# A change to a kernel

A Trainium2 kernel in Tile. Each change is traced through the code before it is run; then its result is given, and at the end why.

## The inputs

From the reference program:

~~~python
D_MODEL = 1024
BATCH = 1
SEQ = 256
DEPTH = 2
DEC_BATCH = 1
DEC_SEQ = 256
PAST_LEN = 128
GRID_W = 64
HEAD_DIM = 64
A_HEADS = D_MODEL // 256
A_V_DIM = 2 * HEAD_DIM
A_WIDTH = A_HEADS * A_V_DIM
B_HEADS = D_MODEL // 128
B_WIDTH = B_HEADS * HEAD_DIM
AB_IN = 3 * A_WIDTH + 3 * B_WIDTH
C_HEADS = D_MODEL // HEAD_DIM
C_KV_HEADS = C_HEADS // 4
C_GROUP = C_HEADS // C_KV_HEADS
C_IN = (C_HEADS + 2 * C_KV_HEADS) * HEAD_DIM
ROPE_AXIS_DIM = HEAD_DIM // 2
ROPE_THETA = 10000.0
NA_ROWS_MAX = 8
NA_COLS = 16
Q_BLOCK = 128
D_FF = 2816
NORM_EPS = 1e-6
N_EVEN = (DEPTH + 1) // 2
N_ODD = DEPTH // 2
kernel_name = 'hybrid_diff_na_axial_gqa_macaron_encoder'
_drawn_inputs = setup_inputs
def setup_inputs(seed: int = 0) -> dict:
    key = jax.random.key(seed)
    keys = jax.random.split(key, 32)
    def nrm(i, shape, scale):
        return scale * jax.random.normal(keys[i], shape, jnp.float32)
    def gain(i, shape):
        return 1.0 + 0.02 * jax.random.normal(keys[i], shape, jnp.float32)
    return {
        'x_prompt': nrm(0, (BATCH, SEQ, D_MODEL), 1.0),
        'x_sample': nrm(1, (DEC_BATCH, DEC_SEQ, D_MODEL), 1.0),
        'ffn1_norm': gain(2, (DEPTH, D_MODEL)),
        'ffn1_w_gate': nrm(3, (DEPTH, D_MODEL, D_FF), D_MODEL ** -0.5),
        'ffn1_w_up': nrm(4, (DEPTH, D_MODEL, D_FF), D_MODEL ** -0.5),
        'ffn1_w_down': nrm(5, (DEPTH, D_FF, D_MODEL), D_FF ** -0.5),
        'mix_norm': gain(6, (DEPTH, D_MODEL)),
        'ab_w_in': nrm(7, (N_EVEN, D_MODEL, AB_IN), D_MODEL ** -0.5),
        'ab_w_out': nrm(8, (N_EVEN, A_WIDTH + B_WIDTH, D_MODEL), (A_WIDTH + B_WIDTH) ** -0.5),
        'a_q_norm': gain(9, (N_EVEN, HEAD_DIM)),
        'a_k_norm': gain(10, (N_EVEN, HEAD_DIM)),
        'a_lambda_q1': nrm(11, (N_EVEN, HEAD_DIM), 0.1),
        'a_lambda_k1': nrm(12, (N_EVEN, HEAD_DIM), 0.1),
        'a_lambda_q2': nrm(13, (N_EVEN, HEAD_DIM), 0.1),
        'a_lambda_k2': nrm(14, (N_EVEN, HEAD_DIM), 0.1),
        'a_sub_norm': gain(15, (N_EVEN, A_V_DIM)),
        'b_q_norm': gain(16, (N_EVEN, HEAD_DIM)),
        'b_k_norm': gain(17, (N_EVEN, HEAD_DIM)),
        'b_rpb': nrm(18, (N_EVEN, B_HEADS, 2 * NA_ROWS_MAX - 1, 2 * NA_COLS - 1), 0.1),
        'c_w_in': nrm(19, (N_ODD, D_MODEL, C_IN), D_MODEL ** -0.5),
        'c_w_out': nrm(20, (N_ODD, C_HEADS * HEAD_DIM, D_MODEL), (C_HEADS * HEAD_DIM) ** -0.5),
        'c_q_norm': gain(21, (N_ODD, HEAD_DIM)),
        'c_k_norm': gain(22, (N_ODD, HEAD_DIM)),
        'ffn2_norm': gain(23, (DEPTH, D_MODEL)),
        'ffn2_w_gate': nrm(24, (DEPTH, D_MODEL, D_FF), D_MODEL ** -0.5),
        'ffn2_w_up': nrm(25, (DEPTH, D_MODEL, D_FF), D_MODEL ** -0.5),
        'ffn2_w_down': nrm(26, (DEPTH, D_FF, D_MODEL), D_FF ** -0.5),
        'final_norm': gain(27, (DEPTH, D_MODEL)),
    }
def setup_inputs(seed=0):
    import zlib
    import numpy as np
    out = dict(_drawn_inputs(seed))
    spreads = {}
    factors = {'ffn1_norm': 3.925,
     'mix_norm': 2.742,
     'a_q_norm': 4.968,
     'a_k_norm': 4.824,
     'a_lambda_k2': 2.714,
     'a_sub_norm': 5.149,
     'b_q_norm': 8.0,
     'b_k_norm': 8.0,
     'b_rpb': 4.661,
     'c_q_norm': 8.0,
     'c_k_norm': 8.0,
     'ffn2_norm': 5.307}
    for name, (base, spread) in spreads.items():
        noise = np.random.default_rng([zlib.crc32(name.encode()), seed]).standard_normal(out[name].shape)
        drawn = base * np.exp(spread * noise) if base else spread * noise
        out[name] = __import__('jax').numpy.asarray(drawn.astype(out[name].dtype))
    for name, factor in factors.items():
        out[name] = (out[name] * factor).astype(out[name].dtype)
    return out
~~~

## The kernel

This version passes the check below. Parts that the changes do not touch are left out, as marked.

~~~python
import math
from contextlib import ExitStack
import concourse.bass as bass
import concourse.tile as tile
from concourse import mybir
from concourse._compat import with_exitstack
F32 = mybir.dt.float32
F32R = mybir.dt.float32r
AF = mybir.ActivationFunctionType
ALU = mybir.AluOpType
AX = mybir.AxisListType
PSUM = bass.MemoryType.PSUM
P = 128
D = 1024
KC = D // P
T = 512
DFF = 2816
NFC = DFF // P
NH = 2
HF = NFC // NH
EPS = 1e-6
LAMBDA_INIT = 0.8 - 0.6 * math.exp(-0.3 * 0)
STAGES = 6
CST = {}
# ... lines 25 to 29 left out
NCST = _n
NPER = CST["lam"][0]
class WeightStream:
    def __init__(self, nc, raw_pool, pool, pieces):
        self.nc = nc
        self.raw_pool = raw_pool
        self.pool = pool
        self.pieces = pieces
        self.raw = {}
        self.ready = {}
        self.n_dma = 0
        self.n_split = 0
        self.n_use = 0
    def load_to(self, i):
        while self.n_dma <= min(i, len(self.pieces) - 1):
            src = self.pieces[self.n_dma]
            n = src.shape[1]
            t = self.raw_pool.tile([P, 2048], F32, tag="raw", name=f"raw{self.n_dma}")
            self.nc.sync.dma_start(t[:, :n], src)
            self.raw[self.n_dma] = (t, n)
            self.n_dma += 1
    def split_to(self, i):
        while self.n_split <= min(i, len(self.pieces) - 1):
            k = self.n_split
            self.load_to(k)
            t, n = self.raw.pop(k)
            hi = self.pool.tile([P, 2048], F32R, tag="wh", name=f"wh{k}")
            lo = self.pool.tile([P, 2048], F32R, tag="wl", name=f"wl{k}")
            self.nc.scalar.activation(hi[:, :n], t[:, :n], AF.Copy)
            self.nc.vector.tensor_tensor(lo[:, :n], t[:, :n], hi[:, :n].bitcast(F32), ALU.subtract)
            self.ready[k] = (hi, lo)
            self.n_split += 1
    def next(self, ahead=2):
        i = self.n_use
        self.n_use += 1
        self.split_to(i + ahead)
        self.load_to(i + ahead + 2)
        return self.ready.pop(i)
@with_exitstack
def hybrid_trunk_kernel(ctx, tc, x, cst, wgu1, wd1, wgu2, wd2, win_ab, wout_ab, win_c, wout_c, ali, nab, y):
    nc = tc.nc
    V, A, G, PE = nc.vector, nc.scalar, nc.gpsimd, nc.tensor
    per = ctx.enter_context(tc.tile_pool(name="per", bufs=1))
    rawp = ctx.enter_context(tc.tile_pool(name="rawp", bufs=2))
    wp = ctx.enter_context(tc.tile_pool(name="wp", bufs=3))
    sm = ctx.enter_context(tc.tile_pool(name="sm", bufs=4))
    acc_p = ctx.enter_context(tc.tile_pool(name="acc_p", bufs=3, space=PSUM))
    sc_p = ctx.enter_context(tc.tile_pool(name="sc_p", bufs=2, space=PSUM))
    tr_p = ctx.enter_context(tc.tile_pool(name="tr_p", bufs=2, space=PSUM))
    pv_p = ctx.enter_context(tc.tile_pool(name="pv_p", bufs=1, space=PSUM))
    ctx.enter_context(tc.manual_schedule())
    def acc(name):
        return acc_p.tile([P, T], F32, tag="acc", name=name)
    def trp(name):
        return tr_p.tile([P, T], F32, tag="tr", name=name)
    def small(w, name):
        return sm.tile([P, 8], F32, tag=name, name=name)[:, :w]
    pieces = []
    for l in range(2):
        for h in range(NH):
            pieces += [wgu1[l, h * HF + f] for f in range(HF)]
            pieces += [wd1[l, h, d] for d in range(KC)]
        if l == 0:
            pieces += [win_ab[i] for i in range(12)] + [wout_ab[i] for i in range(4)]
        else:
            pieces += [win_c[i] for i in range(6)] + [wout_c[i] for i in range(4)]
        for h in range(NH):
            pieces += [wgu2[l, h * HF + f] for f in range(HF)]
            pieces += [wd2[l, h, d] for d in range(KC)]
    ws = WeightStream(nc, rawp, wp, pieces)
    cs = per.tile([P, NPER], F32, name="cs")
    nc.sync.dma_start(cs, cst[:, :NPER])
    X = per.tile([P, KC, T], F32, name="X")
    for c in range(KC):
        nc.sync.dma_start(X[:, c, :], x[c])
    ws.load_to(1)
    def C(name, a=0, b=None):
        o, w = CST[name]
        return cs[:, o + a:o + (w if b is None else b)]
    ident = C("ident")
    def gain(norm, l, c):
        j = (norm * 2 + l) * KC + c
        return C("gain", j, j + 1)
    ones = per.tile([P, P], F32, name="ones")
    V.memset(ones, 1.0)
    mhalf = per.tile([P, 16], F32, name="mhalf")
    V.memset(mhalf, -0.5)
    def pow_rsqrt(out, var):
        G.tensor_tensor(out, var, mhalf[:, :out.shape[1]], ALU.pow)
    class Norm:
        def __init__(self, gains, finals=None):
            self.gains = gains
            self.finals = finals
        def feed(self, c):
            if c == 0:
                self.hi = per.tile([P, KC, T], F32R, tag="xh", name="xh")
                self.lo = per.tile([P, KC, T], F32R, tag="xl", name="xl")
                self.sums = [per.tile([P, T], F32, tag=f"sum{i}", name=f"sum{i}")
                             for i in range(1 if self.finals is None else 2)]
            g = self.gains[c]
            A.activation(self.hi[:, c], X[:, c], AF.Identity, scale=g)
            V.scalar_tensor_tensor(self.lo[:, c], in0=X[:, c], scalar=g, in1=self.hi[:, c].bitcast(F32),
                                   op0=ALU.mult, op1=ALU.subtract)
            for i, s in enumerate(self.sums):
                sc = 1.0 if i == 0 else self.finals[c]
                if c == 0:
                    A.activation(s, X[:, c], AF.Square, scale=sc)
                else:
                    q = per.tile([P, T], F32, tag="sq", name="sq")
                    A.activation(q, X[:, c], AF.Square, scale=sc)
                    V.tensor_tensor(s, s, q, ALU.add)
        def stats(self):
            ps = pv_p.tile([P, T], F32, tag="pv", name="stat")
            n = len(self.sums)
            for i, s in enumerate(self.sums):
                for j in range(4):
                    PE.matmul(ps[:, 4 * i + j:4 * i + j + 1], lhsT=s[:, j * P:(j + 1) * P], rhs=ones[:, 0:1],
                              start=True, stop=True)
            m = small(4, "m")
            V.tensor_scalar(m, ps[:, 0:4], 1.0 / D, EPS, op0=ALU.mult, op1=ALU.add)
            self.r = per.tile([P, 4], F32, tag="r", name="r")
            pow_rsqrt(self.r, m)
            self.s = self.r
            if n == 2:
# ... lines 154 to 161 left out
                self.s = per.tile([P, 4], F32, tag="s", name="s")
                V.tensor_tensor(self.s, q2, self.r, ALU.mult)
        def spread(self, r, pool, tag):
            dg = per.tile([P, 4, P], F32, tag="sq", name="dg")
            V.tensor_tensor(dg, ident.unsqueeze(1).to_broadcast([P, 4, P]),
                            r.unsqueeze(2).to_broadcast([P, 4, P]), ALU.mult)
            ps = pv_p.tile([P, T], F32, tag="pv", name="bc")
            PE.matmul(ps, lhsT=ones, rhs=dg.rearrange("p a b -> p (a b)"), start=True, stop=True)
            out = pool.tile([P, T], F32, tag=tag, name=tag, bufs=1)
            V.tensor_copy(out, ps)
            return out
    def product(ps, terms, first=True, last=True):
        n = len(terms)
        for i, (wh, wl, xh, xl) in enumerate(terms):
            PE.matmul(ps, lhsT=wh, rhs=xh, start=(first and i == 0), stop=False)
            PE.matmul(ps, lhsT=wh, rhs=xl, start=False, stop=False)
            PE.matmul(ps, lhsT=wl, rhs=xh, start=False, stop=(last and i == n - 1))
    def product_t(ps, terms, first=True, last=True):
        n = len(terms)
        for i, (xh, xl, wh, wl) in enumerate(terms):
            PE.matmul(ps, lhsT=xh, rhs=wh, start=(first and i == 0), stop=False)
            PE.matmul(ps, lhsT=xh, rhs=wl, start=False, stop=False)
            PE.matmul(ps, lhsT=xl, rhs=wh, start=False, stop=(last and i == n - 1))
    def ffn(norm, nxt, boundary=None):
        with tc.tile_pool(name="ffn", bufs=2, reuse_waits="tile") as fp:
            S = None
            for h in range(NH):
                acts = []
                for f in range(HF):
                    wh, wl = ws.next()
                    wh = wh.rearrange("p (g k f) -> p g k f", g=2, k=KC)
                    wl = wl.rearrange("p (g k f) -> p g k f", g=2, k=KC)
                    pss = []
                    for g in range(2):
                        ps = acc("gu")
                        product(ps, [(wh[:, g, k], wl[:, g, k], norm.hi[:, k], norm.lo[:, k]) for k in range(KC)])
                        pss.append(ps)
                        if h == 0 and f == 0 and g == 0:
                            norm.stats()
                    if h == 0 and f == 0:
                        S = norm.spread(norm.s, fp, "S")
                    gs = fp.tile([P, T], F32, tag="gs", name="gs")
                    V.tensor_tensor(gs, pss[0], S, ALU.mult)
                    sg = fp.tile([P, T], F32, tag="sg", name="sg")
                    A.activation(sg, gs, AF.Silu)
                    us = fp.tile([P, T], F32, tag="us", name="us")
                    V.tensor_tensor(us, pss[1], S, ALU.mult)
                    a32 = fp.tile([P, T], F32, tag="a32", name="a32")
                    V.tensor_tensor(a32, sg, us, ALU.mult)
                    ah = fp.tile([P, T], F32R, tag="ah", name="ah", bufs=HF + 3)
                    al = fp.tile([P, T], F32R, tag="al", name="al", bufs=HF + 3)
                    A.activation(ah, a32, AF.Copy)
                    V.tensor_tensor(al, a32, ah.bitcast(F32), ALU.subtract)
                    acts.append((ah, al))
                    if boundary is not None and h == 0:
                        if f == 1:
                            R = norm.spread(norm.r, fp, "R")
# ... lines 219 to 222 left out
                for d in range(KC):
                    wh, wl = ws.next()
                    wh = wh[:, :HF * P].rearrange("p (f d) -> p f d", f=HF)
                    wl = wl[:, :HF * P].rearrange("p (f d) -> p f d", f=HF)
# ... lines 227 to 231 left out
    class Interleave:
        def __init__(self, **buffers):
            self.now = 0.0
            self.free = buffers
            self.tasks = []
        def take(self, name):
            self.free[name] -= 1
            assert self.free[name] >= 0, name
        def give(self, name):
            self.free[name] += 1
        def add(self, gen):
            t = [gen, 0.0, None]
            if self.run(t):
                self.tasks.append(t)
        def run(self, t):
            r = next(t[0], None)
            if r is None:
                return False
            t[1], t[2] = self.now + r[0], r[1]
            return True
        def ready(self, t):
            return t[1] <= self.now and self.can(t)
        def can(self, t):
            if callable(t[2]):
                return t[2]()
            return t[2] is None or self.free[t[2]] > 0
        def step(self, force=False):
            for t in self.tasks:
                if self.ready(t):
                    break
            else:
                able = [t for t in self.tasks if self.can(t)]
                if not force or not able:
                    assert not force, "no task can run"
                    return False
                t = min(able, key=lambda t: t[1])
                self.now = max(self.now, t[1])
            if not self.run(t):
                self.tasks.remove(t)
            return True
        def need(self, name):
            while self.free[name] <= 0:
                self.step(True)
        def spent(self, us):
            self.now += us
    def in_proj_group(norm, w, req, stats, il):
        wh, wl = w
        wh = wh.rearrange("p (k n) -> p k n", k=KC)
        wl = wl.rearrange("p (k n) -> p k n", k=KC)
        ps = acc("ip")
        for j in range(2):
            t = 2 * req + j
            cols = slice(t * P, (t + 1) * P)
            for k in range(KC):
                product_t(ps[:, j * 256:(j + 1) * 256], [(norm.hi[:, k, cols], norm.lo[:, k, cols], wh[:, k], wl[:, k])],
                          k == 0, k == KC - 1)
                if k % 4 == 3:
                    il.spent(1.3)
                    if not (j == 1 and k == KC - 1):
                        il.step()
        if stats:
            norm.stats()
        return ps
    def out_proj(merged, nxt, il, korder):
        class Out:
            def __init__(self, d, w):
                self.d = d
                self.w = [a.rearrange("p (d k n) -> p d k n", d=2, k=KC) for a in w]
                self.ps = None
                self.left = list(korder)
            def some(self, n):
                done = 0
                while done < n and self.left and merged.ready(self.left[0]):
                    k = self.left.pop(0)
                    if self.ps is None:
                        self.ps = acc("op")
                    wh, wl = self.w
                    j = self.d % 2
                    product(self.ps, [(wh[:, j, k], wl[:, j, k], merged.hi[:, k], merged.lo[:, k])],
                            k == korder[0], not self.left)
                    il.spent(0.65)
                    done += 1
                if done and not self.left:
                    V.tensor_tensor(X[:, self.d], self.ps, X[:, self.d], ALU.add)
                    nxt.feed(self.d)
                return done
        w0 = ws.next()
        w1 = ws.next(1)
        outs = [Out(0, w0), Out(1, w0), Out(2, w1)]
        while il.tasks:
            if not il.step():
                for o in outs:
                    if o.some(2):
                        break
                else:
                    il.step(True)
        for i, o in enumerate(outs):
            o.some(KC)
            if i == 1:
                ws.split_to(ws.n_use + 1)
        Out(3, w1).some(KC)
        for dp in range(2, 4):
            w = ws.next()
            for j in range(2):
                Out(2 * dp + j, w).some(KC)
    class Merged:
        def __init__(self, pool, il):
            self.il = il
            self.hi = pool.tile([P, KC, T], F32R, name="mh", bufs=1)
            self.lo = pool.tile([P, KC, T], F32R, name="ml", bufs=1)
            self.at = {}
        def ready(self, c):
            t = max(self.at.get((c, r), 1e9) for r in range(2))
            return t < 1e9 and (not self.il.tasks or t + 3.0 <= self.il.now)
        def put(self, c, req, ps, scale=None):
            cols = slice(req * 256, (req + 1) * 256)
            self.at[c, req] = self.il.now
            h, l = self.hi[:, c, cols], self.lo[:, c, cols]
            if scale is None:
                A.activation(h, ps, AF.Copy)
                V.tensor_tensor(l, ps, h.bitcast(F32), ALU.subtract)
            else:
                A.activation(h, ps, AF.Identity, scale=scale)
                V.scalar_tensor_tensor(l, in0=ps, scalar=scale, in1=h.bitcast(F32), op0=ALU.mult, op1=ALU.subtract)
    def scores(il, qT, kT, pool, bias):
        sc = [sc_p.tile([P, T], F32, tag="sc", name="sc") for _ in range(2)]
        for qt in range(2):
            for j in range(2):
                PE.matmul(sc[j][:, qt * 256:(qt + 1) * 256], lhsT=qT[64 * j:64 * j + 64, qt * P:(qt + 1) * P],
                          rhs=kT[64 * j:64 * j + 64, :], start=True, stop=True)
        il.take("e")
        il.spent(1.7)
        e = pool.tile([P, 2, 2, 256], F32, tag="e", name="e")
        nm = small(4, "nm")
        sums = small(4, "sums")
        for j in range(2):
            if bias is None:
                V.tensor_reduce(nm[:, 2 * j:2 * j + 2], sc[j].rearrange("p (a k) -> p a k", a=2), AX.X,
                                ALU.max, negate=True)
            for qt in range(2):
                i = 2 * j + qt
                s = sc[j][:, qt * 256:(qt + 1) * 256]
                if bias is None:
                    A.activation(e[:, j, qt], s, AF.Exp, bias=nm[:, i:i + 1], accum_out=sums[:, i:i + 1])
                else:
                    V.tensor_tensor_reduce(e[:, j, qt], s, bias(j, qt), -1.0, 3.0e38, op0=ALU.add, op1=ALU.min,
                                           accum_out=nm[:, i:i + 1])
                    A.activation(e[:, j, qt], e[:, j, qt], AF.Exp, bias=nm[:, i:i + 1], scale=-1.0,
                                 accum_out=sums[:, i:i + 1])
        rec = small(4, "rec")
        V.reciprocal(rec, sums)
        return e, rec
    def transpose_probs(p, pool):
        tp = trp("pt")
        for kt in range(2):
            for qt in range(2):
                PE.transpose(tp[:, kt * 256 + qt * P:kt * 256 + (qt + 1) * P], p[:, qt, kt * P:(kt + 1) * P], ident)
        return tp
    def pair_unit(il, e, rec, pool, pt_bufs, values, put):
        for j in range(2):
            for qt in range(2):
                i = 2 * j + qt
                V.tensor_scalar(e[:, j, qt], e[:, j, qt], rec[:, i:i + 1], None, op0=ALU.mult)
        yield 7.0, "PT2"
        pts = []
        il.take("PT2")
        for j in range(2):
            tp = transpose_probs(e[:, j], pool)
            pt = pool.tile([P, 2, 256], F32, tag="PT", name="PT", bufs=pt_bufs)
            if j == 0:
                A.activation(pt.rearrange("p a b -> p (a b)"), tp, AF.Copy)
            else:
                V.tensor_copy(pt.rearrange("p a b -> p (a b)"), tp)
            pts.append(pt)
        il.give("e")
        il.spent(0.9)
        yield 3.0, None
        pv = pv_p.tile([P, T], F32, tag="pv", name="pv")
        for kt in range(2):
            for j in range(2):
                PE.matmul(pv[64 * j:64 * j + 64, :256], lhsT=values(kt, j), rhs=pts[j][:, kt], start=(kt == 0),
                          stop=(kt == 1), skip_group_check=True)
        il.give("PT2")
        il.spent(0.9)
        put(pv[:, :256])
    def mixer_ab(norm, nxt):
        with tc.tile_pool(name="ab", bufs=2, reuse_waits="tile") as ap:
            il = Interleave(T=2, qkT=3, e=2, PT=8, PT2=4, o=2)
            merged = Merged(ap, il)
            V_ = {}
            tabs = {}
            lamc = ap.tile([P, 256], F32, name="lamc", bufs=1)
            nc.sync.dma_start(lamc, cst[:, NPER:NPER + 256])
            lamp = ap.tile([P, 2, 64], F32, name="lamp", bufs=1)
            lamv = lamc.rearrange("p (a b d) -> p a b d", a=2, b=2)
            V.tensor_tensor(lamp, lamv[:, :, 0], lamv[:, :, 1], ALU.mult)
            lams = ap.tile([P, 2], F32, name="lams", bufs=1)
            V.tensor_reduce(lams, lamp, AX.X, ALU.add)
            lame = ap.tile([P, 2], F32, name="lame", bufs=1)
            A.activation(lame, lams, AF.Exp)
            coef = ap.tile([P, 4], F32, name="coef", bufs=1)
            V.memset(coef, 1.0)
            nl = ap.tile([P, 1], F32, name="nl", bufs=1)
            V.tensor_tensor(nl, lame[:, 1:2], lame[:, 0:1], ALU.subtract)
            for i in (2, 3):
                V.tensor_scalar(coef[:, i:i + 1], nl, 1.0, -LAMBDA_INIT, op0=ALU.mult, op1=ALU.add)
            asub = ap.tile([P, 1], F32, name="asub", bufs=1)
            V.tensor_scalar(asub, C("asub"), 1.0 - LAMBDA_INIT, None, op0=ALU.mult)
            qk = ap.tile([P, 4], F32, name="qkg", bufs=1)
# ... lines 441 to 443 left out
            def load_tab(key, src):
                t = ap.tile([P, 2, 256], F32, tag="tab", name="tab", bufs=4)
                nc.sync.dma_start(t, src)
                tabs[key] = t
            def v_group(ps, req, half, name):
                if name not in V_:
                    V_[name] = ap.tile([P, 4, 512], F32, tag="V", name=name, bufs=1)
                for j in range(2):
                    t = 2 * req + j
                    A.activation(V_[name][:, t, half * 256:(half + 1) * 256], ps[:, j * 256:(j + 1) * 256],
                                 AF.Identity, scale=norm.r[:, t:t + 1])
            def qk_prepare(ps, req, gq, unit):
                il.take("T")
                tt = ap.tile([P, 512], F32, tag="T", name="T")
                for j in range(2):
# ... lines 459 to 461 left out
                sq = per.tile([P, T], F32, tag="sq", name="tsq")
                A.activation(sq, tt, AF.Square)
                ss = small(8, "ss")
                V.tensor_reduce(ss, sq.rearrange("p (a d) -> p a d", d=64), AX.X, ALU.add)
                ms = small(8, "ms")
                V.tensor_scalar(ms, ss, 1.0 / 64, EPS, op0=ALU.mult, op1=ALU.add)
                rs = small(8, "rs")
                pow_rsqrt(rs, ms)
                V.tensor_tensor(tt.rearrange("p (a d) -> p a d", d=64), tt.rearrange("p (a d) -> p a d", d=64),
                                rs.unsqueeze(2).to_broadcast([P, 8, 64]), ALU.mult)
                yield 7.0, "qkT"
                il.take("qkT")
                tp = trp("qkt")
                for j in range(2):
                    for b in range(2):
                        PE.transpose(tp[:, b * 256 + j * P:b * 256 + (j + 1) * P],
                                     tt[:, j * 256 + b * P:j * 256 + (b + 1) * P], ident)
                qkT = ap.tile([P, 2, 256], F32, tag="qkT", name="qkT", bufs=3)
                for b in range(2):
                    A.activation(qkT[:, b], tp[:, b * 256:(b + 1) * 256], AF.Identity, scale=qk[:, gq + b:gq + b + 1])
                il.give("T")
                il.spent(0.45)
                yield 2.5, "e"
                yield from unit(qkT, req)
            def na_unit(hp):
                def run(qkT, req):
                    e, rec = scores(il, qkT[:, 0], qkT[:, 1], ap, lambda j, qt: tabs["n", 2 * hp + j][:, qt])
                    il.give("qkT")
                    yield from pair_unit(
                        il, e, rec, ap, 8,
                        lambda kt, j: V_["vb"][:, 2 * req + kt, (2 * hp + j) * 64:(2 * hp + j + 1) * 64],
                        lambda ps: merged.put(4 + hp, req, ps))
                return run
            def diff_unit(h):
                def run(qkT, req):
                    e, rec = scores(il, qkT[:, 0], qkT[:, 1], ap, lambda j, qt: tabs["d", h][:, qt])
                    il.give("qkT")
                    cf = small(4, "cf")
                    V.tensor_tensor(cf, rec, coef, ALU.mult)
                    for qt in range(2):
                        V.tensor_scalar(e[:, 1, qt], e[:, 1, qt], cf[:, 2 + qt:3 + qt], None, op0=ALU.mult)
                        V.scalar_tensor_tensor(e[:, 0, qt], in0=e[:, 0, qt], scalar=cf[:, qt:qt + 1],
                                               in1=e[:, 1, qt], op0=ALU.mult, op1=ALU.add)
                    yield 7.0, "PT"
                    il.take("PT")
                    tp = transpose_probs(e[:, 0], ap)
                    pt = ap.tile([P, 2, 256], F32, tag="PT", name="PT", bufs=8)
                    A.activation(pt.rearrange("p a b -> p (a b)"), tp, AF.Copy)
                    il.give("e")
                    il.spent(0.45)
                    yield 3.0, lambda: va_done.get(req, 1e9) + 2.0 <= il.now and il.free["o"] > 0
                    il.take("o")
                    pv = pv_p.tile([P, T], F32, tag="pv", name="pv")
                    for qt in range(2):
                        for kt in range(2):
                            PE.matmul(pv[:, qt * P:(qt + 1) * P], lhsT=pt[:, kt, qt * P:(qt + 1) * P],
                                      rhs=V_["va"][:, 2 * req + kt, h * P:(h + 1) * P],
                                      start=(kt == 0), stop=(kt == 1))
                    il.give("PT")
                    il.spent(1.0)
                    ss = small(2, "oss")
                    o = ap.tile([P, 2, P], F32, tag="o", name="o", bufs=2)
                    for qt in range(2):
                        A.activation(o[:, qt], pv[:, qt * P:(qt + 1) * P], AF.Square, accum_out=ss[:, qt:qt + 1])
                    ms = small(2, "oms")
                    V.tensor_scalar(ms, ss, 1.0 / P, EPS, op0=ALU.mult, op1=ALU.add)
                    rs = small(2, "ors")
                    pow_rsqrt(rs, ms)
                    for qt in range(2):
                        V.tensor_scalar(o[:, qt], pv[:, qt * P:(qt + 1) * P], rs[:, qt:qt + 1], None, op0=ALU.mult)
                    yield 5.0, None
                    tp = trp("ot")
                    for qt in range(2):
                        PE.transpose(tp[:, qt * P:(qt + 1) * P], o[:, qt], ident)
                    il.give("o")
                    il.spent(0.25)
                    merged.put(h, req, tp[:, :256], asub)
                return run
            va_done = {}
            for i in range(12):
                if i == 0:
                    load_tab(("n", 0), nab[0])
                    load_tab(("n", 1), nab[1])
                if 2 <= i < 5:
                    load_tab(("n", 2 * (i - 1)), nab[2 * (i - 1)])
                    load_tab(("n", 2 * (i - 1) + 1), nab[2 * (i - 1) + 1])
                if 5 <= i < 9:
                    load_tab(("d", i - 5), ali[i - 5])
                w = ws.next()
                for req in range(2):
                    ps = in_proj_group(norm, w, req, i == 0 and req == 0, il)
                    if i < 2:
                        v_group(ps, req, i, "vb")
                    elif i < 10:
                        il.need("T")
                        unit, g = (na_unit(i - 2), 2) if i < 6 else (diff_unit(i - 6), 0)
                        il.add(qk_prepare(ps, req, g, unit))
                    else:
                        v_group(ps, req, i - 10, "va")
                        if i == 11:
                            va_done[req] = il.now
                    il.step()
            out_proj(merged, nxt, il, [4, 5, 6, 7, 0, 1, 2, 3])
    def mixer_c(norm, nxt):
        with tc.tile_pool(name="cc", bufs=2, reuse_waits="tile") as ap:
            il = Interleave(T=2, qT=4, e=2, PT2=2)
            merged = Merged(ap, il)
            vt = ap.tile([P, 4, 256], F32, name="cv", bufs=1)
            kT = ap.tile([P, 4, T], F32, name="kT", bufs=1)
            rope = {}
            o0, o1 = CST["cq"][0], NCST
            ropec = ap.tile([P, o1 - o0], F32, name="ropec", bufs=1)
            nc.sync.dma_start(ropec, cst[:, o0:o1])
            def RC(name):
                o, w = CST[name]
                return ropec[:, o - o0:o - o0 + w]
            for nm in ("cq", "ck"):
                rc = ap.tile([P, 2, 64], F32, name=nm + "c", bufs=1)
                rsn = ap.tile([P, 2, 64], F32, name=nm + "s", bufs=1)
# ... lines 581 to 585 left out
            def roped(ps, req, nm):
                tt = ap.tile([P, 512], F32, tag="T", name="T")
# ... lines 588 to 591 left out
                sq = per.tile([P, T], F32, tag="sq", name="tsq")
# ... lines 593 to 600 left out
                a = ap.tile([P, 512], F32, tag="ra", name="ra")
                b = ap.tile([P, 512], F32, tag="rb", name="rb", bufs=1)
# ... lines 603 to 613 left out
            def k_prepare(ps, req):
                il.take("e")
                a, rs = roped(ps, req, "ck")
                kd = ap.tile([P, 2, 4, 2, 64], F32, tag="e", name="kd")
                for j in range(2):
                    for s in range(2):
                        V.tensor_tensor(kd[:, j, :, s], a[:, j * 256:(j + 1) * 256].rearrange("p (h d) -> p h d", d=64),
                                        rs[:, 4 * j:4 * j + 4].unsqueeze(2).to_broadcast([P, 4, 64]), ALU.mult)
                yield 9.0, None
                il.spent(0.9)
                for half in range(2):
                    tp = trp("kt")
                    for g in range(2):
                        for j in range(2):
                            PE.transpose(tp[:, g * 256 + j * P:g * 256 + (j + 1) * P],
                                         kd[:, j, 2 * half + g].rearrange("p s d -> p (s d)"), ident)
                    A.activation(kT[:, 2 * half:2 * half + 2, req * 256:(req + 1) * 256],
                                 tp.rearrange("p (g q) -> p g q", g=2), AF.Copy)
                il.give("e")
            def q_prepare(ps, req, kv):
                il.take("T")
                a, rs = roped(ps, req, "cq")
                av = a.rearrange("p (h d) -> p h d", d=64)
                V.tensor_tensor(av, av, rs.unsqueeze(2).to_broadcast([P, 8, 64]), ALU.mult)
                yield 9.0, "qT"
                il.take("qT")
                il.spent(0.45)
                tp = trp("qt")
                for b in range(2):
                    for j in range(2):
                        PE.transpose(tp[:, b * 256 + j * P:b * 256 + (j + 1) * P],
                                     a[:, j * 256 + b * P:j * 256 + (b + 1) * P], ident)
                qT = ap.tile([P, 2, 256], F32, tag="qT", name="qT", bufs=4)
                A.activation(qT.rearrange("p a b -> p (a b)"), tp, AF.Copy, scale=0.125)
                il.give("T")
                yield 2.5, "e"
                il.add(unit(qT, 0, req, kv))
                yield 1.0, "e"
                yield from unit(qT, 1, req, kv)
            def unit(qT, b, req, kv):
                e, rec = scores(il, qT[:, b], kT[:, kv, req * 256:(req + 1) * 256], ap, None)
                if b == 1:
                    il.give("qT")
                yield from pair_unit(il, e, rec, ap, 4,
                                     lambda kt, j: vt[:, 2 * req + kt, kv * 64:(kv + 1) * 64],
                                     lambda ps: merged.put(2 * kv + b, req, ps))
            for i in range(6):
                w = ws.next()
                for req in range(2):
                    ps = in_proj_group(norm, w, req, i == 0 and req == 0, il)
                    if i == 0:
                        il.need("e")
                        il.add(k_prepare(ps, req))
                    elif i == 1:
# ... lines 668 to 676 left out
    def gains(norm, l):
        return [gain(norm, l, c) for c in range(KC)]
    def finish(norm):
        norm.stats()
        R = norm.spread(norm.r, per, "sum0")
        for c in range(KC):
            V.scalar_tensor_tensor(X[:, c], in0=X[:, c], scalar=gain(3, 1, c), in1=R, op0=ALU.mult, op1=ALU.mult)
            nc.sync.dma_start(y[c], X[:, c])
    comb = per.tile([P, KC], F32, name="comb")
# ... lines 686 to 714 left out
def kernel(**inputs):
    import numpy as np
    import concourse.bacc as bacc
    from concourse.bass_utils import run_bass_kernel_spmd
    f32 = np.float32
    a = {k: np.asarray(v) for k, v in inputs.items()}
    con = np.ascontiguousarray
    x = con(np.concatenate([a["x_prompt"][0], a["x_sample"][0]], 0).T).reshape(KC, P, T)
    def gate_up(g, u):
        w = np.stack([g, u], 1).reshape(2, 2, KC, P, NFC, P)
        return con(w.transpose(0, 4, 3, 1, 2, 5)).reshape(2, NFC, P, 2 * KC * P)
    def down(w):
        w = w.reshape(2, NH, HF, P, KC, P)
        return con(w.transpose(0, 1, 4, 3, 2, 5)).reshape(2, NH, KC, P, HF * P)
    def in_proj(w, cols):
        w = w[:, cols].reshape(KC, P, -1, 256)
        return con(w.transpose(2, 1, 0, 3)).reshape(-1, P, KC * 256)
    def out_proj(w):
        w = w.reshape(KC, P, 4, 2, P)
        return con(w.transpose(2, 1, 3, 0, 4)).reshape(4, P, 2 * KC * P)
# ... lines 735 to 749 left out
    row, col = pos // 64, pos % 64
# ... lines 751 to 759 left out
    cos = np.tile(np.cos(ang).astype(f32).reshape(256, 1, 32), (1, 2, 1)).reshape(256, 64)
    sn = np.sin(ang).astype(f32).reshape(256, 32)
    sin = np.concatenate([-sn, sn], 1)
    def tok(t):
        return con(t.reshape(2, P, 64).transpose(1, 0, 2)).reshape(P, 128)
    def rows(v):
        return np.broadcast_to(v[None, :], (P, v.shape[0]))
# ... lines 767 to 769 left out
    parts = {
# ... lines 771 to 773 left out
        "qk": np.stack([np.tile(a[k][0], 2) for k in ("a_q_norm", "a_k_norm", "b_q_norm", "b_k_norm")], 1),
# ... lines 775 to 788 left out
    args = [nc.dram_tensor(k, v.shape, F32, kind="ExternalInput").ap() for k, v in arrays.items()]
    args.append(nc.dram_tensor("y", (KC, P, T), F32, kind="ExternalOutput").ap())
# ... lines 791 to 796 left out
~~~

## The check

Each version is built for the chip and then run in the instruction-level simulator with its race detector on. The run must end, and the outputs must be finite and agree with the reference within bounds. A version can fail by a data race, a semaphore race, a deadlock, NaN or inf, wrong values, a read of memory that it has not written, or a refusal by the build. The simulator fills memory that was never written with NaN and refuses most reads of bytes that still belong to an earlier tile. Tile gives a tile its slot at its first write; tiles of one tag take their slots in the order in which the code first writes them, while other ready work may be reordered; a deadlock over slots is found when the kernel is built.

## Change 1, to the kernel above

~~~diff
--- before.py
+++ after.py
@@ -40,6 +40,7 @@
         self.n_dma = 0
         self.n_split = 0
         self.n_use = 0
+        self.col = 0
     def load_to(self, i):
         while self.n_dma <= min(i, len(self.pieces) - 1):
             src = self.pieces[self.n_dma]
@@ -48,22 +49,34 @@
             self.nc.sync.dma_start(t[:, :n], src)
             self.raw[self.n_dma] = (t, n)
             self.n_dma += 1
-    def split_to(self, i):
-        while self.n_split <= min(i, len(self.pieces) - 1):
-            k = self.n_split
-            self.load_to(k)
-            t, n = self.raw.pop(k)
+    def split_some(self, i, cols):
+        if self.n_split > min(i, len(self.pieces) - 1):
+            return False
+        k = self.n_split
+        self.load_to(k)
+        t, n = self.raw[k]
+        if self.col == 0:
             hi = self.pool.tile([P, 2048], F32R, tag="wh", name=f"wh{k}")
             lo = self.pool.tile([P, 2048], F32R, tag="wl", name=f"wl{k}")
-            self.nc.scalar.activation(hi[:, :n], t[:, :n], AF.Copy)
-            self.nc.vector.tensor_tensor(lo[:, :n], t[:, :n], hi[:, :n].bitcast(F32), ALU.subtract)
             self.ready[k] = (hi, lo)
+        hi, lo = self.ready[k]
+        c = slice(self.col, min(self.col + cols, n))
+        self.nc.scalar.activation(hi[:, c], t[:, c], AF.Copy)
+        self.nc.vector.tensor_tensor(lo[:, c], t[:, c], hi[:, c].bitcast(F32), ALU.subtract)
+        self.col += cols
+        if self.col >= n:
+            self.col = 0
             self.n_split += 1
+            del self.raw[k]
+        return True
+    def split_to(self, i):
+        while self.split_some(i, 2048):
+            pass
     def next(self, ahead=2):
         i = self.n_use
         self.n_use += 1
         self.split_to(i + ahead)
-        self.load_to(i + ahead + 2)
+        self.load_to(i + 4)
         return self.ready.pop(i)
 @with_exitstack
 def hybrid_trunk_kernel(ctx, tc, x, cst, wgu1, wd1, wgu2, wd2, win_ab, wout_ab, win_c, wout_c, ali, nab, y):
@@ -240,14 +253,14 @@
         def give(self, name):
             self.free[name] += 1
         def add(self, gen):
-            t = [gen, 0.0, None]
+            t = [gen, 0.0, None, True]
             if self.run(t):
                 self.tasks.append(t)
         def run(self, t):
             r = next(t[0], None)
             if r is None:
                 return False
-            t[1], t[2] = self.now + r[0], r[1]
+            t[1], t[2], t[3] = self.now + r[0], r[1], len(r) == 2
             return True
         def ready(self, t):
             return t[1] <= self.now and self.can(t)
@@ -256,6 +269,9 @@
                 return t[2]()
             return t[2] is None or self.free[t[2]] > 0
         def step(self, force=False):
+            for t in [t for t in self.tasks if not t[3]]:
+                if self.ready(t) and not self.run(t):
+                    self.tasks.remove(t)
             for t in self.tasks:
                 if self.ready(t):
                     break
@@ -287,6 +303,7 @@
                           k == 0, k == KC - 1)
                 if k % 4 == 3:
                     il.spent(1.3)
+                    ws.split_some(ws.n_use + 1, 512)
                     if not (j == 1 and k == KC - 1):
                         il.step()
         if stats:
@@ -315,7 +332,7 @@
                     V.tensor_tensor(X[:, self.d], self.ps, X[:, self.d], ALU.add)
                     nxt.feed(self.d)
                 return done
-        w0 = ws.next()
+        w0 = ws.next(1)
         w1 = ws.next(1)
         outs = [Out(0, w0), Out(1, w0), Out(2, w1)]
         while il.tasks:
@@ -378,21 +395,25 @@
                                            accum_out=nm[:, i:i + 1])
                     A.activation(e[:, j, qt], e[:, j, qt], AF.Exp, bias=nm[:, i:i + 1], scale=-1.0,
                                  accum_out=sums[:, i:i + 1])
+        return e, sums
+    def inverse(sums):
         rec = small(4, "rec")
         V.reciprocal(rec, sums)
-        return e, rec
+        return rec
     def transpose_probs(p, pool):
         tp = trp("pt")
         for kt in range(2):
             for qt in range(2):
                 PE.transpose(tp[:, kt * 256 + qt * P:kt * 256 + (qt + 1) * P], p[:, qt, kt * P:(kt + 1) * P], ident)
         return tp
-    def pair_unit(il, e, rec, pool, pt_bufs, values, put):
+    def pair_unit(il, e, sums, pool, pt_bufs, values, put):
+        yield 4.0, None, 0
+        rec = inverse(sums)
         for j in range(2):
             for qt in range(2):
                 i = 2 * j + qt
                 V.tensor_scalar(e[:, j, qt], e[:, j, qt], rec[:, i:i + 1], None, op0=ALU.mult)
-        yield 7.0, "PT2"
+        yield 2.0, "PT2"
         pts = []
         il.take("PT2")
         for j in range(2):
@@ -467,9 +488,10 @@
                 V.tensor_scalar(ms, ss, 1.0 / 64, EPS, op0=ALU.mult, op1=ALU.add)
                 rs = small(8, "rs")
                 pow_rsqrt(rs, ms)
+                yield 5.0, None, 0
                 V.tensor_tensor(tt.rearrange("p (a d) -> p a d", d=64), tt.rearrange("p (a d) -> p a d", d=64),
                                 rs.unsqueeze(2).to_broadcast([P, 8, 64]), ALU.mult)
-                yield 7.0, "qkT"
+                yield 2.0, "qkT"
                 il.take("qkT")
                 tp = trp("qkt")
                 for j in range(2):
@@ -485,24 +507,25 @@
                 yield from unit(qkT, req)
             def na_unit(hp):
                 def run(qkT, req):
-                    e, rec = scores(il, qkT[:, 0], qkT[:, 1], ap, lambda j, qt: tabs["n", 2 * hp + j][:, qt])
+                    e, sums = scores(il, qkT[:, 0], qkT[:, 1], ap, lambda j, qt: tabs["n", 2 * hp + j][:, qt])
                     il.give("qkT")
                     yield from pair_unit(
-                        il, e, rec, ap, 8,
+                        il, e, sums, ap, 8,
                         lambda kt, j: V_["vb"][:, 2 * req + kt, (2 * hp + j) * 64:(2 * hp + j + 1) * 64],
                         lambda ps: merged.put(4 + hp, req, ps))
                 return run
             def diff_unit(h):
                 def run(qkT, req):
-                    e, rec = scores(il, qkT[:, 0], qkT[:, 1], ap, lambda j, qt: tabs["d", h][:, qt])
+                    e, sums = scores(il, qkT[:, 0], qkT[:, 1], ap, lambda j, qt: tabs["d", h][:, qt])
                     il.give("qkT")
+                    yield 4.0, None, 0
                     cf = small(4, "cf")
-                    V.tensor_tensor(cf, rec, coef, ALU.mult)
+                    V.tensor_tensor(cf, inverse(sums), coef, ALU.mult)
                     for qt in range(2):
                         V.tensor_scalar(e[:, 1, qt], e[:, 1, qt], cf[:, 2 + qt:3 + qt], None, op0=ALU.mult)
                         V.scalar_tensor_tensor(e[:, 0, qt], in0=e[:, 0, qt], scalar=cf[:, qt:qt + 1],
                                                in1=e[:, 1, qt], op0=ALU.mult, op1=ALU.add)
-                    yield 7.0, "PT"
+                    yield 2.5, "PT"
                     il.take("PT")
                     tp = transpose_probs(e[:, 0], ap)
                     pt = ap.tile([P, 2, 256], F32, tag="PT", name="PT", bufs=8)
@@ -527,9 +550,10 @@
                     V.tensor_scalar(ms, ss, 1.0 / P, EPS, op0=ALU.mult, op1=ALU.add)
                     rs = small(2, "ors")
                     pow_rsqrt(rs, ms)
+                    yield 3.0, None, 0
                     for qt in range(2):
                         V.tensor_scalar(o[:, qt], pv[:, qt * P:(qt + 1) * P], rs[:, qt:qt + 1], None, op0=ALU.mult)
-                    yield 5.0, None
+                    yield 1.5, None
                     tp = trp("ot")
                     for qt in range(2):
                         PE.transpose(tp[:, qt * P:(qt + 1) * P], o[:, qt], ident)
@@ -547,7 +571,7 @@
                     load_tab(("n", 2 * (i - 1) + 1), nab[2 * (i - 1) + 1])
                 if 5 <= i < 9:
                     load_tab(("d", i - 5), ali[i - 5])
-                w = ws.next()
+                w = ws.next(1)
                 for req in range(2):
                     ps = in_proj_group(norm, w, req, i == 0 and req == 0, il)
                     if i < 2:
@@ -651,14 +675,14 @@
                 yield 1.0, "e"
                 yield from unit(qT, 1, req, kv)
             def unit(qT, b, req, kv):
-                e, rec = scores(il, qT[:, b], kT[:, kv, req * 256:(req + 1) * 256], ap, None)
+                e, sums = scores(il, qT[:, b], kT[:, kv, req * 256:(req + 1) * 256], ap, None)
                 if b == 1:
                     il.give("qT")
-                yield from pair_unit(il, e, rec, ap, 4,
+                yield from pair_unit(il, e, sums, ap, 4,
                                      lambda kt, j: vt[:, 2 * req + kt, kv * 64:(kv + 1) * 64],
                                      lambda ps: merged.put(2 * kv + b, req, ps))
             for i in range(6):
-                w = ws.next()
+                w = ws.next(1)
                 for req in range(2):
                     ps = in_proj_group(norm, w, req, i == 0 and req == 0, il)
                     if i == 0:
~~~

### Trace

1. The hunks, in order.
 - `WeightStream`: a column cursor `col`. `split_to` is rebuilt on `split_some(i, cols)`, which touches tags `raw` (2 slots), `wh` and `wl` (3 each). `next` now loads to `i + 4` whatever `ahead` is.
 - `Interleave`: tasks get a fourth field, False for a 3-tuple yield. `step` first runs every ready task of that kind.
 - `in_proj_group`: `ws.split_some(ws.n_use + 1, 512)` after every four k.
 - `out_proj`: `w0 = ws.next(1)`.
 - `scores` returns `sums`; `inverse` makes `rec` later. Tags `sums` and `rec` have 4 slots each.
 - `pair_unit`: a yield before the reciprocal.
 - `qk_prepare`: a yield between `pow_rsqrt(rs, ms)` and its use.
 - `diff_unit`: a yield before `cf`, and one between `pow_rsqrt` of `ors` and the `V.tensor_scalar` that reads `pv` (PSUM, 1 slot).
 - Mixer loops: `ws.next(1)` in both; `unit` in `mixer_c` renamed for `sums`.

2. Split columns. For n = 2048, cols = 512, the slices are 0:512, 512:1024, 1024:1536, 1536:2048. Then `col` is 0, `n_split` rises, and `raw[k]` is deleted. `in_proj_group` calls it at k = 3 and 7 for j = 0 and 1, so four calls finish piece i+2 within request 0. In request 1, `n_split` is i+3, above `n_use + 1` = i+2, so the call returns False. With `split_to`, cols = 2048 covers a piece in one trip. A down piece has 11*128 = 1408 columns, and `min(self.col + cols, n)` clips it. Every column a matmul reads is written by a split emitted before `ready.pop(i)`, since `split_to(i + 1)` precedes the pop. Closed.

3. Raw slots. At mixer trip i, splits reach i+1 and loads reach i+4, so raw i+2, i+3 and i+4 are outstanding in 2 slots. Does the third DMA close a cycle? It waits for the split of i+2, emitted in group i. That split reads raw i+2, loaded two trips earlier on the same queue. The sync work of trip i+1 (tables, raw i+5) is emitted after that split. Table loads can hold the queue too: at i = 3, `load_tab(("n", 4), nab[4])` reuses the slot of n0, whose request-1 scores come later in the code. Those scores need tables n0 and n1, both loaded at i = 0, and transposes, and piece 5, split in group 3, was loaded at trip 1. No return edge appears. It also shows that a first write may be written in the code ahead of the reader that frees its slot. Only a dependency cycle is fatal.

4. `wh` slots. During group i, pieces i, i+1 and i+2 are live: 3 of 3. Piece i+2 takes the slot of i-1, whose matmuls were emitted in group i-1. In `out_proj`, with first piece 12, `w0` splits to 13 and `w1` to 14. After outputs 0 and 1, `ws.split_to(ws.n_use + 1)` splits 15 into the slot of 12, whose readers are all emitted. Closed.

5. Small tiles over the new yields. `sums` lives from `scores` to `inverse(sums)` while its task holds `e` (count 2): at most 2 of 4 slots. `rs` in `qk_prepare` lives while `T` is held: at most 2 of 4. `ors` lives while `o` is held: at most 2 of 4. Operands and engines of the moved instructions are unchanged, with G on SBUF only. The left-out part of `qk_prepare` lies before these lines. Closed.

6. The `step` prelude iterates over a copy, so removal is safe. `ready` on a 3-tuple with None tests only time. In `out_proj`, `step(True)` picks the earliest able task of either kind and moves `now` to it, so waiting tasks finish in Python. No assertion is hit.

7. PSUM `pv` across the new yield. `pv_p` has `bufs=1`. In `diff_unit` the order is now: PE writes `pv`; `A.activation(o[:, qt], pv...` Square; `ms` on V; `pow_rsqrt(rs, ms)` on G; `yield 3.0, None, 0`; then V reads `pv` again in `V.tensor_scalar(o[:, qt], pv[...], rs...)`. Before the change these stood together, with no yield while `pv` still had a reader to come. Can another task write a `pv` tile inside the gap?

8. Timing by hand. All diff pv stages wait on `va_done.get(req, 1e9) + 2.0 <= il.now and il.free["o"] > 0`. `va_done[0]` is set after group i = 11, request 0. Diff heads 0 to 3 were added at i = 6 to 9. Each needs three ordinary steps before that gate (qkT, scores, PT), and each `in_proj_group` with its trailing `il.step()` offers four. Groups 10 and 11 add no tasks. With `PT=8`, several diff tasks are therefore parked at the gate.
 About 2 us after `va_done[0]`, head 0 request 0 runs: `o` goes 2 to 1, `il.spent(1.0)`, now = t, and its second half is due at t+3.0. The next step comes at t+1.3 in `in_proj_group`, or at t directly in `out_proj`. The prelude finds head 0 not due. The ordinary loop finds another parked request-0 head with `o` = 1 free, and runs its pv stage. Nothing counts `pv`; `o=2` admits both.

9. The resulting order, with pv1 for the first unit and pv2 for the second:
 - PE: matmul into pv1, then matmul into pv2. The second needs the sole slot, freed only after pv1's last reader.
 - A: Square of pv1, then Square of pv2.
 - V: ms1, then ms2, later the `tensor_scalar` reading pv1.
 ms2 reads `ss` from the Square of pv2, which needs the matmul into pv2, which needs pv1 released, which needs the `tensor_scalar` behind ms2 on V. The Trainium skill states that VectorE's queue is strict FIFO, so if the builder places V's instructions in code order, that instruction cannot pass ms2. The cycle closes.

10. Could the builder move the pv1 read ahead of ms2? The trunk enters `tc.manual_schedule()`, and code order is what the `Interleave` counters are built around: `take` and `give` guard finite slots. Under code order on V there is no escape. If ready work were hoisted, rs1 depends only on pv1's own chain and the cycle would dissolve. That is the remaining uncertainty.

11. Remaining places. `pair_unit` writes and drains its own `pv` inside one stage, so two of these do not overlap each other; but an NA pair still unfinished could also land in the diff gap. `mixer_c` has no diff unit: its `pv` never spans a yield. The new yield before `cf` holds `e`, counted 2, and touches no PSUM. `merged.put(h, req, tp[:, :256], asub)` still follows its transposes in the same stage.

12. Weighing. The weight stream, the small tiles and the scheduler prelude close. The single `pv` slot held over `yield 3.0, None, 0` is met on the traced timeline by a second diff unit, and yields a slot cycle between PE, A and V. No stale read should come first, because the new tile waits for the old one's readers. The forecast is a deadlock, found at build.

Verdict before the run: it deadlocks (chance of passing: 9 in 100).

### Result

The version deadlocked.

~~~text
DeadlockException: Deadlock detected!
Tile raw54_4719 (needed by I-4720, InstDMACopy from kernel.py::49) is waiting for a slot of tag 'raw' of pool 'rawp' (bufs=2); all of that tag's slots are held by raw52_4359, raw53_4555.
Tile pv_4690 (needed by I-4691, InstMatmult from kernel.py::540) is waiting for a slot of tag 'pv' (without tag= or offset=, a tile's tag is its name) of pool 'pv_p' (bufs=1); all of that tag's slots are held by pv_4665.
If the tiles on a line above must be live at the same time, raise bufs= for their tag or give some of them another tag.
  line 815, in kernel: with tile.TileContext(nc) as tc:
~~~

## Trying a fix

Steps 7 to 9 found it: `pv_4690`, wanted by matmul I-4691 at line 540, is the second diff unit's tile, and `pv_4665` the parked one's in the 1-slot tag. The `raw54_4719` line likely follows. The repair tried here emits pv's last read before the yield.

~~~diff
--- before.py
+++ after.py
@@ -551,7 +551,8 @@
                     rs = small(2, "ors")
                     pow_rsqrt(rs, ms)
+                    V.tensor_copy(o.rearrange("p a b -> p (a b)"), pv[:, :256])
                     yield 3.0, None, 0
                     for qt in range(2):
-                        V.tensor_scalar(o[:, qt], pv[:, qt * P:(qt + 1) * P], rs[:, qt:qt + 1], None, op0=ALU.mult)
+                        V.tensor_scalar(o[:, qt], o[:, qt], rs[:, qt:qt + 1], None, op0=ALU.mult)
                     yield 1.5, None
                     tp = trp("ot")
~~~

The fp32 copy overwrites the Square output, which only `accum_out` needed, and is the last reader of `pv`, written before the yield. A second unit's matmul then waits only for earlier code, and `o` stays within its counted 2 slots. The scaling in place uses the same values. No count or space grows. The remaining risk is a slot cycle further on, in `out_proj` or `mixer_c`, that the first one hid; the counts there appear to close, so a pass is likely. Chance of passing: 89 in 100.

The patched version passed the check.

The run confirms that ending `pv`'s reads before the yield is enough, not that each hunk of the change is sound alone; the patched version was not run on a chip. The patch cures the fault, keeps every yield and gives up no part of the change, at the price of one more VectorE copy per diff unit. The message does not say which unit holds `pv_4665`. The patch moves only a diff unit's last read of `pv` ahead of the yield, and the stall goes, so the holder was a parked diff unit.

## Why change 1 failed

The rule comes from the code and the message: a tile of a one-slot tag must not be first written ahead of its predecessor's last reader when that reader stands behind work that needs the new tile. In the earlier passing kernel no yield stood between the write of `pv` in `diff_unit` and its last read, so no other task could come between them.

On a chip. The build stops while the instructions are being ordered, so no program exists and nothing reaches a chip.

The trace in hindsight. Steps 7 to 9 decided it. The recount of step 8 holds: after `va_done[0]`, taken as time 0, the trailing `il.step()` is the first step, and the third, at 2.6 if the two before it spend nothing, is the first that can run a parked unit. If it does, `now` becomes 3.6, and the next step at 4.9 precedes the due time of 6.6.

The result settles the doubt of step 10: the builder did not hoist the read. Step 8's claim that other heads are already parked leaned on `PT=8` and step counts, with part of `qk_prepare` left out.

Step 11's second danger, an NA pair landing in the gap, is closed in the patched version too, since `pv` has no reader left after the yield. The trace did not foresee the raw line, though step 3's count of i+2, i+3 and i+4 in two slots fits it. The patched version leaves the weight stream as it was and passes, so that wait was a consequence of the stall on `pv` and no second fault.

To carry over. When a yield is added inside a hand-interleaved task under `tc.manual_schedule()`, list every tile that is written before it and still read after it. For each, finish its reads before the yield, or check that the scheduler's counters keep other tasks from first-writing more tiles of that tag than the tag has slots left while this one is held, or show that the reader that frees the slot does not stand behind work that needs the new tile, as step 3 does for `raw`.
